# A change to a kernel

A Trainium2 kernel in Tile for eight cores. Each change is traced through the code before it is run; then its result is given, and at the end why.

## The inputs

From the reference program:

~~~python
D_MODEL = 1024
BATCH = 1
SEQ = 256
DEPTH = 2
MIX_WIDTH = D_MODEL
GM_HEADS = 4
GM_WIDTH = MIX_WIDTH // 2
GM_HEAD_DIM = GM_WIDTH // GM_HEADS
GM_CHUNK = 128
GLA_HEADS = 4
GLA_WIDTH = MIX_WIDTH - GM_WIDTH
GLA_DV = GLA_WIDTH // GLA_HEADS
GLA_KEY_WIDTH = GLA_WIDTH // 2
GLA_DK = GLA_KEY_WIDTH // GLA_HEADS
GLA_GATE_RANK = 16
GLA_TAU = 16.0
GLA_CHUNK = 64
IN_COLS = 2 * GM_WIDTH + 2 * GLA_KEY_WIDTH + 2 * GLA_WIDTH + GLA_GATE_RANK
D_FF = 2816
N_EXPERTS = 8
TOP_K = 2
D_FF_EXPERT = 3584
N_DENSE = (DEPTH + 1) // 2
N_MOE = DEPTH // 2
LN_EPS = 1e-5
RMS_EPS = 1e-6
DEEPNORM_ALPHA = (2 * DEPTH) ** 0.25
DEEPNORM_BETA = (8 * DEPTH) ** -0.25
kernel_name = 'hybrid_gmlp_gla_deepnorm_moe'
_drawn_inputs = setup_float32
def setup_float32(seed: int = 0) -> dict:
    key = jax.random.key(0)
    ks = jax.random.split(key, 22)
    nrm = jax.random.normal
    f32 = jnp.float32
    D = D_MODEL
    return {
        'x': nrm(ks[0], (BATCH, SEQ, D), f32),
        'w_in': nrm(ks[1], (DEPTH, D, IN_COLS), f32) * D ** -0.5,
        'gm_ws': nrm(ks[2], (DEPTH, GM_HEADS, GM_CHUNK, GM_CHUNK), f32) * GM_CHUNK ** -0.5,
        'gm_bs': 1.0 + 0.1 * nrm(ks[3], (DEPTH, GM_HEADS, GM_CHUNK), f32),
        'gm_ln_g': 1.0 + 0.1 * nrm(ks[4], (DEPTH, GM_WIDTH), f32),
        'gm_ln_b': 0.02 * nrm(ks[5], (DEPTH, GM_WIDTH), f32),
        'gla_wa2': nrm(ks[6], (DEPTH, GLA_GATE_RANK, GLA_KEY_WIDTH), f32) * GLA_GATE_RANK ** -0.5,
        'gla_ba': 0.1 * nrm(ks[7], (DEPTH, GLA_KEY_WIDTH), f32),
        'gla_norm_g': 1.0 + 0.1 * nrm(ks[8], (DEPTH, GLA_WIDTH), f32),
        'w_out': nrm(ks[9], (DEPTH, MIX_WIDTH, D), f32) * MIX_WIDTH ** -0.5 * DEEPNORM_BETA,
        'ln_mix_g': 1.0 + 0.1 * nrm(ks[10], (DEPTH, D), f32),
        'ln_mix_b': 0.02 * nrm(ks[11], (DEPTH, D), f32),
        'ffn_w_gate': nrm(ks[12], (N_DENSE, D, D_FF), f32) * D ** -0.5,
        'ffn_w_up': nrm(ks[13], (N_DENSE, D, D_FF), f32) * D ** -0.5,
        'ffn_w_down': nrm(ks[14], (N_DENSE, D_FF, D), f32) * D_FF ** -0.5 * DEEPNORM_BETA,
        'router_w': nrm(ks[15], (N_MOE, D, N_EXPERTS), f32) * D ** -0.5,
        'exp_w_gate': nrm(ks[16], (N_MOE, N_EXPERTS, D, D_FF_EXPERT), f32) * D ** -0.5,
        'exp_w_up': nrm(ks[17], (N_MOE, N_EXPERTS, D, D_FF_EXPERT), f32) * D ** -0.5,
        'exp_w_down': nrm(ks[18], (N_MOE, N_EXPERTS, D_FF_EXPERT, D), f32) * D_FF_EXPERT ** -0.5 * DEEPNORM_BETA,
        'ln_ffn_g': 1.0 + 0.1 * nrm(ks[19], (DEPTH, D), f32),
        'ln_ffn_b': 0.02 * nrm(ks[20], (DEPTH, D), f32),
    }
def setup_float32(seed=0):
    import zlib
    import numpy as np
    out = dict(_drawn_inputs(seed))
    spreads = {}
    factors = {'gm_ln_b': 8.0, 'gla_ba': 5.099}
    for name, (base, spread) in spreads.items():
        noise = np.random.default_rng([zlib.crc32(name.encode()), seed]).standard_normal(out[name].shape)
        drawn = base * np.exp(spread * noise) if base else spread * noise
        out[name] = __import__('jax').numpy.asarray(drawn.astype(out[name].dtype))
    for name, factor in factors.items():
        out[name] = (out[name] * factor).astype(out[name].dtype)
    return out
def setup_inputs():
    return {k: jnp.asarray(v).astype(jnp.bfloat16) for k, v in setup_float32(0).items()}
~~~

## The kernel

This version passes the check below. Parts that the changes do not touch are left out, as marked.

~~~python
import contextlib
import numpy as np
import concourse.bass as bass
import concourse.tile as tile
from concourse import mybir
BF = mybir.dt.bfloat16
F32 = mybir.dt.float32
U32 = mybir.dt.uint32
ALU = mybir.AluOpType
ACT = mybir.ActivationFunctionType
AX = mybir.AxisListType
ALPHA = float((2 * 2) ** 0.25)
H4 = ("core_b", "hbm")
ALL8 = ("core_a", "core_b", "hbm")
# ... lines 15 to 24 stand in the diff
        "gm_bs": (None, H4, None),
        "gm_ln_g": (None, H4),
        "gm_ln_b": (None, H4),
# ... lines 28 to 33 stand in the diff
        "exp_w_gate": (None, PAIR, None, "hbm"),
        "exp_w_up": (None, PAIR, None, "hbm"),
        "exp_w_down": (None, PAIR, "hbm", None),
    }
def kernel(tc, ins, outs):
    nc = tc.nc
    pid = nc.partition_id()
    hd = pid % 4
    ch = pid // 4
# ... lines 43 to 45 left out
    with st:
        const = st.enter_context(tc.tile_pool(name="const", bufs=1))
        act = st.enter_context(tc.tile_pool(name="act", bufs=1))
        ep = st.enter_context(tc.tile_pool(name="ep", bufs=EPB))
        wk = st.enter_context(tc.tile_pool(name="wk", bufs=1))
        pm = st.enter_context(tc.tile_pool(name="pm", bufs=8, space=bass.MemoryType.PSUM))
        def bank(name="bank"):
            return pm.tile([128, 512], F32, name=name, tag="bank")
        st.enter_context(tc.manual_schedule(engines={ET.Activation, ET.PE, ET.DVE, ET.SP}))
# ... lines 55 to 64 stand in the diff
            if depth is not None and len(bulk) >= depth:
                tc.add_manual_dep(d.ins, bulk[-depth].ins.name,
                                  mybir.DependencyInfo(mybir.DependencyClass.Sync, mybir.DependencyReason.DATA),
                                  reason="bounded number of loads in flight")
# ... lines 69 to 90 stand in the diff
        tab = const.tile([128, 4], F32, name="tab")
        vrA = const.tile([8, 128], BF, name="vrA")
        nc.vector.memset(vrA[:], 0.0)
        vrB = const.tile([64, 128], BF, name="vrB")
        wa2 = const.tile([16, 2, 64], BF, name="wa2")
        ws_sb = const.tile([128, 2, 128], BF, name="ws_sb")
# ... lines 97 to 120 stand in the diff
        fuA = etile("fuA")[:].rearrange("p (kb f) -> p kb f", kb=8)
        fB = etile("fB")[:].rearrange("p (kb f) -> p kb f", kb=8)
        fdA = etile("fdA")[:].rearrange("p (j d) -> p j d", j=2)
        fdB = etile("fdB")
        gs_, us_ = [ins[n][0].rearrange("(kb p) f -> p kb f", p=128) for n in ("ffn_w_gate", "ffn_w_up")]
        for t, src in ((fgA, gs_), (fuA, us_)):
            for k4 in (0, 4):
                load(t[:, k4:k4 + 4, :], src[:, k4:k4 + 4, 0:256], DEPTH_IF)
        load(fB[:, :, 0:96], gs_[:, :, 256:352], DEPTH_IF)
        load(fB[:, :, 96:192], us_[:, :, 256:352], DEPTH_IF)
# ... lines 131 to 141 stand in the diff
                t = etile("ed")[:].rearrange("p (j d) -> p j d", j=2)
                src = ins["exp_w_down"][0, e].rearrange("(j p) d -> p j d", p=128)
                for jj in range(2):
                    load(t[:, jj, :], src[:, 2 * c + jj, :], DEPTH_IF)
            else:
                t = etile("eg")[:].rearrange("p (kb f) -> p kb f", kb=8)
                src = ins["exp_w_gate" if kind == "g" else "exp_w_up"][0, e].rearrange("(kb p) f -> p kb f", p=128)
# ... lines 149 to 160 stand in the diff
        nc.vector.memset(zero_b[:], 0.0)
        ident_f = const.tile([128, 128], F32, name="ident_f")
        nc.gpsimd.affine_select(out=ident_f[:], in_=ones_f[:], pattern=[[1, 128]], compare_op=ALU.is_equal, fill=0.0, base=0, channel_multiplier=-1)
        ident = const.tile([128, 128], BF, name="ident")
        nc.vector.tensor_copy(ident[:], ident_f[:])
        triu = const.tile([128, 128], F32, name="triu")
        nc.gpsimd.affine_select(out=triu[:], in_=ones_f[:], pattern=[[1, 128]], compare_op=ALU.is_ge, fill=0.0, base=0, channel_multiplier=-1)
# ... lines 168 to 170 left out
        ones_b = const.tile([128, 128], BF, name="ones_b")
        nc.vector.memset(ones_b[:], 1.0)
        o1024 = const.tile([128, 128], BF, name="o1024")
        nc.vector.memset(o1024[:], 1.0 / 1024)
        o128 = const.tile([128, 128], BF, name="o128")
# ... lines 176 to 185 stand in the diff
            nc.scalar.activation(o, i, ACT.Ln, bias=epsc[:, which:which + 1])
            nc.scalar.activation(o, o, ACT.Exp, scale=-0.5)
        def warm(n):
            if n:
                p = bank("warm")
# ... lines 191 to 205 stand in the diff
            sem_i[0] += 1
            n = cc.remote_dma_broadcast_einops(dst, src, remote_sem=s, **pat)
            return lambda: cc.wait_inc(s, n, acquire=[dst])
        def a2a():
            ws = [xchg(recv[h][:], send[h][:], rearrange="R p S f -> S p R f") for h in range(2)]
            for w in ws:
                w()
        def ag(dst, src, pat):
            xchg(dst, src, repeat=pat)()
        warm(12)
        xT = act.tile([128, 8, 256], BF, name="xT", tag="B")
        for half in range(2):
            for q4 in range(2):
                p = bank("xtp")
                pb = p[:].bitcast(BF)
                for kb in range(4):
                    nc.tensor.transpose(pb[:, kb * 128:(kb + 1) * 128], xin[:, half, (q4 * 4 + kb) * 128:(q4 * 4 + kb + 1) * 128], ident[:])
                o = xT[:, q4 * 4:q4 * 4 + 4, half * 128:(half + 1) * 128]
                src = pb[:, 0:512].rearrange("p (kb t) -> p kb t", kb=4)
                if q4:
                    nc.vector.tensor_copy(o, src)
                else:
# ... lines 228 to 247 stand in the diff
            lo = hl[:, 1, :].rearrange("p (kb i) -> p kb i", i=32)
            nc.vector.tensor_scalar(hi, src, ALPHA, None, ALU.mult)
            nc.vector.scalar_tensor_tensor(lo, src, ALPHA, hi, ALU.mult, ALU.subtract)
            return hl
        wsT, scst = [], []
        def spatial_consts(l):
            p = bank("wsps")
            pb = p[:].bitcast(BF)
            nc.tensor.transpose(pb[:, 0:128], ws_sb[:, l, :], ident[:])
            w = const.tile([128, 128], BF, name=f"wsT{l}")
            nc.vector.tensor_tensor(w[:], pb[:, 0:128], triu[:], ALU.mult)
            wsT.append(w)
            p2 = bank("wsps2")
            nc.tensor.matmul(p2[:, 0:128], ones_b[0:1, :], lnb_row[0:1, l, :], start=True, stop=True)
            bt = const.tile([128, 128], BF, name=f"bt{l}")
            nc.vector.tensor_copy(bt[:], p2[:, 0:128])
            p3 = bank("wsps3")
            nc.tensor.matmul(p3[:, 0:128], bt[:], w[:], start=True, stop=False)
            nc.tensor.matmul(p3[:, 0:128], ones_b[0:1, :], bs_row[0:1, l, :], start=False, stop=True)
# ... lines 267 to 484 stand in the diff
        hT = [wk.tile([128, 256], BF, name=f"hT{j}") for j in range(3)]
        for j in range(3):
            m = 128 if j < 2 else 96
            pg, pu = bank("pg"), bank("pu")
# ... lines 489 to 497 left out
        table(LNEXP)
        wd = [bank(f"wd{i}") for i in range(4)]
        def fdown(b, js):
            for kb in (2 * b, 2 * b + 1):
                for j in js:
                    m = 128 if j < 2 else 96
# ... lines 504 to 516 stand in the diff
            if b < 2:
# ... lines 518 to 542 stand in the diff
        def route(xb, xn):
            table(SILU)
            lg = bank("lg")
            lg_sb = wk.tile([16, 2, 8], F32, name="lg_sb")
            xj = xn[:].rearrange("p kb (i j) -> p kb j i", j=2)
# ... lines 548 to 552 left out
            xbj = xb[:].rearrange("p kb (i j) -> p kb j i", j=2)
            for j, k0, k1, eng in ((1, 0, 5, nc.scalar.copy), (0, 0, 8, nc.vector.tensor_copy), (1, 5, 8, nc.vector.tensor_copy)):
                pb = bank("tokp")[:].bitcast(BF)
                for kb in range(k0, k1):
                    nc.tensor.transpose(pb[0:16, (kb - k0) * 128:(kb - k0 + 1) * 128], xbj[:, kb, j, :], ident[:])
                eng(xs[:, j, k0 * 128:k1 * 128], pb[0:16, 0:(k1 - k0) * 128])
# ... lines 559 to 565 stand in the diff
            for b in bs:
                nc.tensor.matmul(b[:], zero_b[:, 0:128], zero_b[:], start=True, stop=False, skip_group_check=True)
        lgf = lgx[:].rearrange("p (j e) -> p j e", e=8)
# ... lines 569 to 583 left out
        th = wk.tile([128, 2], F32, name="th")
# ... lines 585 to 657 left out
        def slots2(e, b, p):
            pb = p[:].bitcast(BF)
# ... lines 660 to 720 left out
        for b in range(4):
            scatter(1, b, gu[b])
            o = send[b // 2][:, :, (b % 2) * 64:(b % 2 + 1) * 64].rearrange("p s (k i j) -> p k j s i", k=2, j=2)
            src = gu[b][:].rearrange("p (k j s i) -> p k j s i", k=2, j=2, i=16)
            for k in range(2):
                if b % 2:
                    nc.vector.tensor_copy(o[:, k], src[:, k])
                else:
# ... lines 729 to 741 stand in the diff
~~~

## The check

Each version is built for the chip and then run in the instruction-level simulator with its race detector on. The run must end, and the outputs must be finite and agree with the reference within bounds. A version can fail by a data race, a semaphore race, a deadlock, NaN or inf, wrong values, a read of memory that it has not written, or a refusal by the build. The simulator fills memory that was never written with NaN and refuses most reads of bytes that still belong to an earlier tile. Tile gives a tile its slot at its first write; tiles of one tag take their slots in the order in which the code first writes them, while other ready work may be reordered; a deadlock over slots is found when the kernel is built.

## Change 1, to the kernel above

~~~diff
--- before.py
+++ after.py
@@ -15,10 +15,10 @@
 PAIR = ("core_a", "core_b")
 G = [list(range(8))]
 I32 = mybir.dt.int32
-EPB = 29
-DEPTH_IF = 3
-W_A2A = 8
-W_AG = 8
+EPB = 27
+DEPTH_IF = 4
+W_A2A = 10
+W_AG = 24
 def input_shard_spec():
     return {
         "gm_ws": (None, H4, None, None),
@@ -28,6 +28,7 @@
         "gla_wa2": (None, None, H4),
         "gla_ba": (None, H4),
         "gla_norm_g": (None, H4),
+        "w_out": (None, ALL8, None),
         "ffn_w_gate": (None, None, ALL8),
         "ffn_w_up": (None, None, ALL8),
         "ffn_w_down": (None, ALL8, None),
@@ -55,10 +56,9 @@
         GELU, LNEXP, SILU = "gelu_and_others", "natural_log_exp_and_others", "silu_and_others"
         def table(name):
             nc.scalar.preload_act_table_set(name)
-        table(GELU)
         xin = act.tile([128, 2, 1024], BF, name="xin", tag="A")
         nc.sync.dma_start(out=xin[:, 0, :], in_=ins["x"][0, 0:128, :])
-        nc.sync.dma_start(out=xin[:, 1, :], in_=ins["x"][0, bass.ds(ch * 128, 128), :])
+        nc.sync.dma_start(out=xin[:, 1, :], in_=ins["x"][0, 128:256, :])
         bulk = []
         def load(o, i, depth=None):
             d = nc.sync.dma_start(out=o, in_=i)
@@ -69,22 +69,20 @@
             bulk.append(d)
         def etile(name):
             return ep.tile([128, 2048], BF, name=name, tag="ew")
-        SECT = {"gv": (512, 128, 128, 0, 0), "a": (2560, 16, 0, 2, 128), "u": (0, 128, 128, 1, 0), "g": (2048, 128, 128, 1, 128),
-                "k": (1280, 64, 64, 2, 64), "v": (1536, 128, 128, 0, 128), "q": (1024, 64, 64, 2, 0)}
+        SECT = {"a": (2560, 16, 1, 128), "k": (hd * 64 + 1280, 64, 1, 64), "q": (hd * 64 + 1024, 64, 1, 0),
+                "s2": (hd * 128 + ch * 1024 + 512, 128, 0, 128), "s1": (hd * 128 + ch * 2048, 128, 0, 0)}
         def win_tiles(l):
-            return [etile(f"win{l}{i}")[:].rearrange("p (kb c) -> p kb c", kb=8) for i in range(3)]
+            return [etile(f"win{l}{i}")[:].rearrange("p (kb c) -> p kb c", kb=8) for i in range(2)]
         def load_sec(l, t, nm, depth=None):
-            off, w, mul, i, dst = SECT[nm]
-            src = ins["w_in"][l][:, bass.ds(hd * mul + off, w)] if mul else ins["w_in"][l][:, off:off + w]
+            off, w, i, dst = SECT[nm]
+            src = ins["w_in"][l][:, off:off + w] if isinstance(off, int) else ins["w_in"][l][:, bass.ds(off, w)]
             load(t[i][:, :, dst:dst + w], src.rearrange("(kb p) c -> p kb c", p=128), depth)
-        def load_wout(l, depth=None):
-            t = etile(f"wout{l}")[:].rearrange("p (i d) -> p i d", i=2)
-            for i in range(2):
-                load(t[:, i, :], ins["w_out"][l][bass.ds(hd * 128 + 512 * i, 128), :], depth)
+        def load_wout(l, t, depth=None):
+            t = t[:, l, :]
+            load(t, ins["w_out"][l], depth)
             return t
         tab_np = np.zeros((8, 128, 4), np.float32)
         for c in range(8):
-            tab_np[c, :, 0] = c // 4
             tab_np[c, :, 1] = 2 * (c // 2)
             tab_np[c, :, 2] = 2 * (c // 2) + 1
         tab_d = nc.inline_tensor(tab_np, name="core_tab")
@@ -97,24 +95,19 @@
         bs_row = const.tile([1, 2, 128], BF, name="bs_row")
         lnb_row = const.tile([1, 2, 128], BF, name="lnb_row")
         rw_sb = const.tile([128, 8, 8], BF, name="rw_sb")
-        nc.scalar.dma_start(out=vrA[4:6, 0:64], in_=ins["gla_ba"][:, :])
+        for h in range(2):
+            nc.scalar.dma_start(out=vrA[4:6, h * 64:h * 64 + 64], in_=ins["gla_ba"][:, :])
         nc.scalar.dma_start(out=wa2[:], in_=ins["gla_wa2"].rearrange("l r c -> r l c"))
+        nc.scalar.dma_start(out=vrA[2:4, :], in_=ins["gla_norm_g"][:, :])
         nc.scalar.dma_start(out=vrA[0:2, :], in_=ins["gm_ln_g"][:, :])
-        nc.scalar.dma_start(out=vrA[2:4, :], in_=ins["gla_norm_g"][:, :])
-        cmask = tab[:, 0:1]
         win = [win_tiles(0)]
-        load_sec(0, win[0], "gv")
-        load_sec(0, win[0], "a")
-        load_sec(0, win[0], "u")
+        for nm in SECT:
+            load_sec(0, win[0], nm)
+        wout_t = const.tile([128, 2, 1024], BF, name="wout")
+        wout = [load_wout(0, wout_t)]
         nc.sync.dma_start(out=ws_sb[:], in_=ins["gm_ws"].rearrange("l h t s -> t (l h) s"))
-        load_sec(0, win[0], "g")
         nc.sync.dma_start(out=bs_row[:], in_=ins["gm_bs"].rearrange("l h t -> h l t"))
         nc.sync.dma_start(out=lnb_row[:], in_=ins["gm_ln_b"].rearrange("(o l) c -> o l c", o=1))
-        load_sec(0, win[0], "k")
-        load_sec(0, win[0], "v")
-        load_sec(0, win[0], "q")
-        nc.sync.dma_start(out=tab[:], in_=tab_d[bass.ds(pid, 1), :, :].rearrange("o p f -> (o p) f"))
-        wout = [load_wout(0)]
         for i, nm in enumerate(["ln_mix_g", "ln_mix_b", "ln_ffn_g", "ln_ffn_b"]):
             nc.sync.dma_start(out=vrB[16 * i:16 * i + 16, :], in_=ins[nm].rearrange("l (kb p) -> (l kb) p", p=128))
         fgA = etile("fgA")[:].rearrange("p (kb f) -> p kb f", kb=8)
@@ -131,11 +124,12 @@
         for j in range(2):
             load(fdA[:, j, :], ins["ffn_w_down"][0][j * 128:j * 128 + 128, :], DEPTH_IF)
         load(fdB[0:96, 0:1024], ins["ffn_w_down"][0][256:352, :], DEPTH_IF)
+        nc.sync.dma_start(out=tab[:], in_=tab_d[bass.ds(pid, 1), :, :].rearrange("o p f -> (o p) f"))
         nc.sync.dma_start(out=rw_sb[:], in_=ins["router_w"][0].rearrange("(kb p) e -> p kb e", p=128))
         win.append(win_tiles(1))
         for nm in SECT:
             load_sec(1, win[1], nm, DEPTH_IF)
-        wout.append(load_wout(1, DEPTH_IF))
+        wout.append(load_wout(1, wout_t, DEPTH_IF))
         chunks = {}
         def load_chunk(e, kind, c):
             if kind == "d":
@@ -149,12 +143,15 @@
                 for k4 in (0, 4):
                     load(t[:, k4:k4 + 4, :], src[:, k4:k4 + 4, c * 256:(c + 1) * 256], DEPTH_IF)
             chunks[e, kind, c] = t
+        order = []
         for e in range(2):
             for c in range(7):
-                load_chunk(e, "g", c)
-                load_chunk(e, "u", c)
-            for c in range(7):
-                load_chunk(e, "d", c)
+                order += [(e, "g", c), (e, "u", c)]
+            order += [(e, "d", c) for c in range(7)]
+        def prefetch(n):
+            for _ in range(n):
+                load_chunk(*order.pop(0))
+        prefetch(EPB - 9)
         ones_f = const.tile([128, 128], F32, name="ones_f")
         nc.vector.memset(ones_f[:], 1.0)
         zero_b = const.tile([128, 512], BF, name="zero_b")
@@ -176,10 +173,14 @@
         nc.vector.memset(o128[:], 1.0 / 128)
         slot_f = const.tile([128, 256], F32, name="slot_f")
         nc.gpsimd.iota(slot_f[:], pattern=[[1, 256]], base=1, channel_multiplier=0, allow_small_or_imprecise_dtypes=True)
-        scanm = const.tile([64, 256], F32, name="scanm")
+        scanm = const.tile([128, 128], F32, name="scanm")
         nc.vector.memset(scanm[:], 1.0)
-        for c in (0, 128, 192):
+        for c in (0, 64):
             nc.vector.memset(scanm[:, c:c + 1], 0.0)
+        sc = const.tile([128, 2, 128], BF, name="sc")
+        nc.gpsimd.memset(sc[64:128, :, 0:64], 0.0)
+        kpT = const.tile([128, 128], BF, name="kpT")
+        nc.gpsimd.memset(kpT[:, 0:64], 0.0)
         slot_i = const.tile([128, 256], BF, name="slot_i")
         triu_b = const.tile([128, 128], BF, name="triu_b")
         def rsqrt(o, i, which):
@@ -191,15 +192,12 @@
                 for _ in range(n):
                     nc.tensor.matmul(p[:, 0:256], zero_b[:, 0:128], zero_b[:, 0:256], start=True, stop=True)
         send = [act.tile([128, 8, 128], BF, name=f"send{h}") for h in range(2)]
-        for h in range(2):
-            nc.gpsimd.memset(send[h][:], 0.0)
         recv = [act.tile([128, 8, 128], BF, name=f"recv{h}") for h in range(2)]
         xg = act.tile([128, 8, 256], BF, name="xg")
         xtok = act.tile([128, 2, 1024], BF, name="xtok")
         lgx = act.tile([128, 16], F32, name="lgx")
-        fin = nc.dram_tensor("fin", [256, 1024], BF)
         cc = st.enter_context(tc.collective(
-            replica_groups=G, sems=13, shared_outs=[recv[0][:], recv[1][:], xg[:], xtok[:], lgx[:], fin[:, :]]))
+            replica_groups=G, sems=13, shared_outs=[recv[0][:], recv[1][:], xg[:], xtok[:], lgx[:]]))
         sem_i = [0]
         def xchg(dst, src, **pat):
             s = cc.sems[sem_i[0]]
@@ -228,20 +226,22 @@
                     nc.scalar.copy(o, src)
         vecA = const.tile([128, 8], F32, name="vecA")
         vecB = const.tile([128, 64], F32, name="vecB")
+        lnx = const.tile([128, 8, 256], BF, name="lnx")
         def lnvec(i, l):
             return vecB[:, 16 * i + 8 * l:16 * i + 8 * l + 8]
-        ngh = const.tile([128, 2], F32, name="ngh")
         def consts_a():
             p = bank("vps")
             pb = p[:].bitcast(BF)
             nc.tensor.transpose(pb[:, 0:8], vrA[:], ident[0:8, 0:8])
             nc.vector.tensor_copy(vecA[:], pb[:, 0:8])
-            nc.vector.tensor_scalar(ngh[:], vecA[:, 2:4], 0.5, None, ALU.mult)
         def consts_b():
             p = bank("vps")
             pb = p[:].bitcast(BF)
             nc.tensor.transpose(pb[:, 0:64], vrB[:], ident[0:64, 0:64])
             nc.vector.tensor_copy(vecB[:], pb[:, 0:64])
+            for l in range(2):
+                for i in range(4):
+                    nc.gpsimd.tensor_copy(lnx[:, 2 * i + l, :].rearrange("p (kb t) -> p kb t", t=32), lnvec(i, l).unsqueeze(2).to_broadcast([128, 8, 32]))
         def residual(src):
             hl = act.tile([128, 2, 256], BF, name="hl", tag="hl")
             hi = hl[:, 0, :].rearrange("p (kb i) -> p kb i", i=32)
@@ -267,218 +267,234 @@
             c = const.tile([128, 128], F32, name=f"scst{l}")
             nc.vector.tensor_copy(c[:], p3[:, 0:128])
             scst.append(c)
-        def mixer(l, xo, xp):
-            w = win[l]
-            def sec(nm, kb):
-                _, n, _, i, o = SECT[nm]
-                return w[i][:, kb, o:o + n]
-            def proj(ps, nm, x):
-                for kb in range(8):
-                    nc.tensor.matmul(ps, sec(nm, kb), x(kb), start=(kb == 0), stop=(kb == 7))
-            def projt(ps, nm, x):
-                for kb in range(8):
-                    nc.tensor.matmul(ps, x(kb), sec(nm, kb), start=(kb == 0), stop=(kb == 7))
-            b4 = bank("b4")
-            gvp = b4[:, 0:128]
-            projt(gvp, "gv", xo)
-            gv = wk.tile([128, 128], F32, name="gv")
-            nc.scalar.activation(gv[:], gvp, ACT.Gelu)
-            b1 = bank("b1")
-            proj(b1[0:16, 128:256], "a", xo)
-            proj(b1[0:16, 0:128], "a", xp)
+        def out_proj(l, o):
+            for b in range(4):
+                p = bank(f"wd{b}")
+                for k in range(2):
+                    kb = 2 * b + k
+                    nc.tensor.matmul(p[:, k * 256:(k + 1) * 256], wout[l][:, kb * 128:(kb + 1) * 128], o[:], start=(k == 0), stop=(k == 1), skip_group_check=True)
+                to_send(b, p)
+        def to_send(b, p):
+            o = send[b // 2][:, :, (b % 2) * 64:(b % 2 + 1) * 64].rearrange("p s (k i) -> p k s i", i=32)
+            src = p[:].rearrange("p (k s i) -> p k s i", k=2, i=32)
+            if b % 2:
+                nc.vector.tensor_copy(o, src)
+            else:
+                nc.scalar.copy(o, src)
+        def proj(ps, l, nm, x):
+            _, n, i, o = SECT[nm]
+            for kb in range(8):
+                nc.tensor.matmul(ps, win[l][i][:, kb, o:o + n], x(kb), start=(kb == 0), stop=(kb == 7))
+        def projt(ps, l, nm, x):
+            _, n, i, o = SECT[nm]
+            for kb in range(8):
+                nc.tensor.matmul(ps, x(kb), win[l][i][:, kb, o:o + n], start=(kb == 0), stop=(kb == 7))
+        def gate_head(l, x, xc):
+            table(GELU)
+            bv = bank("bv")
+            for c in range(2):
+                projt(bv[:, c * 128:(c + 1) * 128], l, "s2", lambda kb: xc(kb, c))
+            gv = wk.tile([128, 2, 128], F32, name="gv", tag="T1")
+            nc.scalar.activation(gv[:].rearrange("p c t -> p (c t)"), bv[:, 0:256], ACT.Gelu)
+            bu = bank("bu")
+            proj(bu[:, 0:256], l, "s1", x)
+            ug = wk.tile([128, 256], F32, name="ug", tag="T2")
+            nc.scalar.activation(ug[:], bu[:, 0:256], ACT.Gelu)
+            table(LNEXP)
+            mv = wk.tile([128, 2, 2], F32, name="mv")
+            for c in range(2):
+                stt = wk.tile([128, 6], F32, name=f"stt{c}")
+                nc.vector.bn_stats(stt[:], gv[:, c, :])
+                nc.vector.bn_aggr(mv[:, c, :], stt[:])
+            rs = wk.tile([128, 2], F32, name="rs")
+            rsqrt(rs[:], mv[:, :, 1], 0)
+            spatial_consts(l)
+            vh = wk.tile([128, 2, 128], BF, name="vh", tag="T5")
+            bs = bank("bs")
+            for c in range(2):
+                nc.vector.tensor_scalar(vh[:, c, :], gv[:, c, :], mv[:, c, 0:1], rs[:, c:c + 1], ALU.subtract, ALU.mult)
+                nc.tensor.matmul(bs[:, c * 128:(c + 1) * 128], vh[:, c, :], wsT[l][:], start=True, stop=True)
+            sp = wk.tile([128, 2, 128], F32, name="sp", tag="T3")
+            nc.vector.scalar_tensor_tensor(sp[:], bs[:, 0:256].rearrange("p (c t) -> p c t", c=2), vecA[:, l:l + 1],
+                                           scst[l][:].unsqueeze(1).to_broadcast([128, 2, 128]), ALU.mult, ALU.add)
+            oa = wk.tile([128, 256], BF, name="oa", tag="T4")
+            nc.vector.tensor_tensor(oa[:], sp[:].rearrange("p c t -> p (c t)"), ug[:], ALU.mult)
+            warm(8)
+            out_proj(l, oa)
+        def attention_head(l, x, xm, xc):
+            table(LNEXP)
+            ba_ = bank("ba")
+            proj(ba_[0:16, 0:256], l, "a", x)
             a_sb = wk.tile([16, 256], BF, name="a_sb")
-            nc.vector.tensor_copy(a_sb[:], b1[0:16, 0:256])
-            if l == 0:
-                consts_a()
-            b12 = bank("b12")
-            uT = b12[:, 0:128]
-            proj(uT, "u", xo)
-            ug = wk.tile([128, 128], F32, name="ug")
-            nc.scalar.activation(ug[:], uT, ACT.Gelu)
+            nc.vector.tensor_copy(a_sb[:], ba_[0:16, 0:256])
+            bk = bank("bk")
+            for c in range(2):
+                proj(bk[64 * c:64 * c + 64, 0:128], l, "k", lambda kb: xm(kb, c))
             bz = bank("bz")
-            zT = bz[0:64, 0:256]
-            nc.tensor.matmul(zT, wa2[:, l, :], a_sb[:], start=True, stop=True)
-            b11 = bank("b11")
-            gT = b11[:, 0:128]
-            proj(gT, "g", xo)
-            tg = wk.tile([128, 128], F32, name="tg")
-            nc.scalar.activation(tg[:], gT, ACT.Tanh, scale=0.5)
-            table(LNEXP)
-            stt = wk.tile([128, 6], F32, name="stt")
-            nc.vector.bn_stats(stt[:], gv[:])
-            mv = wk.tile([128, 2], F32, name="mv")
-            nc.vector.bn_aggr(mv[:], stt[:])
-            ba = vecA[0:64, 4 + l:5 + l]
-            t1 = wk.tile([64, 256], F32, name="t1")
-            nc.scalar.activation(t1[:], zT, ACT.Abs, bias=ba)
+            for c in range(2):
+                nc.tensor.matmul(bz[64 * c:64 * c + 64, 0:128], wa2[:, l, :], a_sb[:, c * 128:(c + 1) * 128], start=True, stop=True)
+            ba = vecA[:, 4 + l:5 + l]
+            t1 = wk.tile([128, 128], F32, name="t1")
+            nc.scalar.activation(t1[:], bz[:, 0:128], ACT.Abs, bias=ba)
             nc.scalar.activation(t1[:], t1[:], ACT.Exp, scale=-1.0)
             nc.scalar.activation(t1[:], t1[:], ACT.Ln, bias=1.0)
-            if l == 0:
-                spatial_consts(0)
-            sg = wk.tile([128, 128], F32, name="sg")
-            nc.vector.scalar_tensor_tensor(sg[:], tg[:], 1.0, gT, ALU.add, ALU.mult)
-            mz = wk.tile([64, 256], F32, name="mz")
-            nc.vector.tensor_scalar(mz[:], zT, ba, 0.0, ALU.add, ALU.min)
+            mz = wk.tile([128, 128], F32, name="mz")
+            nc.vector.tensor_scalar(mz[:], bz[:, 0:128], ba, 0.0, ALU.add, ALU.min)
             nc.vector.tensor_tensor(mz[:], mz[:], t1[:], ALU.subtract)
-            bc = wk.tile([64, 256], F32, name="bc")
+            bc = wk.tile([128, 128], F32, name="bc")
             nc.vector.tensor_tensor_scan(bc[:], scanm[:], mz[:], 0.0, ALU.mult, ALU.add)
-            rs = wk.tile([128, 1], F32, name="rs")
-            rsqrt(rs[:], mv[:, 1:2], 0)
-            b2 = bank("b2")
-            kT = b2[0:64, 0:256]
-            proj(kT[:, 128:256], "k", xo)
-            proj(kT[:, 0:128], "k", xp)
-            b5 = bank("b5")
-            projt(b5[:, 0:128], "v", xo)
-            projt(b5[:, 128:256], "v", xp)
-            v_sb = wk.tile([128, 128], BF, name="v_sb")
-            vp_sb = wk.tile([128, 128], BF, name="vp_sb")
             bq = bank("bq")
-            qT = bq[0:64, 0:128]
-            proj(qT, "q", xo)
+            for c in range(2):
+                proj(bq[64 * c:64 * c + 64, 0:128], l, "q", lambda kb: xm(kb, c))
+            bv = bank("bv")
+            for c in range(2):
+                projt(bv[:, c * 128:(c + 1) * 128], l, "s2", lambda kb: xc(kb, c))
+            bg = bank("bg")
+            gT = bg[:, 0:256]
+            proj(gT, l, "s1", x)
             i16 = 1.0 / 16
-            last = wk.tile([64, 2], F32, name="last")
-            nc.vector.tensor_scalar(last[:, 0:1], bc[:, 127:128], i16, None, ALU.mult)
-            nc.vector.tensor_scalar(last[:, 1:2], bc[:, 191:192], i16, None, ALU.mult)
-            e1 = wk.tile([64, 128], F32, name="e1")
-            e2 = wk.tile([64, 128], F32, name="e2")
-            e3 = wk.tile([64, 128], F32, name="e3")
-            e4 = wk.tile([64, 64], F32, name="e4")
-            nc.scalar.activation(e1[:], bc[:, 128:256], ACT.Exp, scale=i16)
-            nc.scalar.activation(e2[:], bc[:, 128:256], ACT.Exp, scale=-i16)
-            nc.scalar.activation(e3[:], bc[:, 0:128], ACT.Exp, scale=-i16, bias=last[:, 0:1])
-            nc.scalar.activation(e4[:], bc[:, 128:192], ACT.Exp, scale=-i16, bias=last[:, 1:2])
-            nc.scalar.copy(v_sb[:], b5[:, 0:128])
-            nc.scalar.copy(vp_sb[:], b5[:, 128:256])
-            vh = wk.tile([128, 128], BF, name="vh")
-            nc.vector.tensor_scalar(vh[:], gv[:], mv[:, 0:1], rs[:], ALU.subtract, ALU.mult)
-            qc = wk.tile([64, 128], BF, name="qc")
-            nc.vector.scalar_tensor_tensor(qc[:], qT, 0.125, e1[:], ALU.mult, ALU.mult)
-            kA = wk.tile([64, 64], BF, name="kA")
-            kcat = wk.tile([64, 128], BF, name="kcat")
+            e1 = wk.tile([128, 128], F32, name="e1")
+            e2 = wk.tile([128, 128], F32, name="e2")
+            nc.scalar.activation(e2[:], bc[:], ACT.Exp, scale=-i16)
+            nc.scalar.activation(e1[:], bc[:], ACT.Exp, scale=i16)
+            v_sb = wk.tile([128, 2, 128], BF, name="v_sb")
+            nc.scalar.copy(v_sb[:].rearrange("p c t -> p (c t)"), bv[:, 0:256])
+            kA = wk.tile([128, 64], BF, name="kA")
+            kcat = wk.tile([128, 128], BF, name="kcat")
             kp = wk.tile([64, 128], BF, name="kp")
-            qs = wk.tile([64, 128], BF, name="qs")
-            nc.vector.tensor_tensor(kA[:], kT[:, 128:192], e2[:, 0:64], ALU.mult)
-            nc.vector.scalar_tensor_tensor(kp[:], kT[:, 0:128], cmask[0:64, :], e3[:], ALU.mult, ALU.mult)
-            nc.vector.tensor_tensor(kcat[:, 64:128], kT[:, 192:256], e2[:, 64:128], ALU.mult)
-            nc.vector.tensor_tensor(kcat[:, 0:64], kT[:, 128:192], e4[:], ALU.mult)
-            b13 = bank("b13")
-            nc.tensor.matmul(b13[:, 0:128], vh[:], wsT[l][:], start=True, stop=True)
-            b6 = bank("b6")
-            sA = b6[0:64, 0:64]
-            sB = b6[:, 64:128]
-            nc.tensor.matmul(sA, kA[:], qc[:, 0:64], start=True, stop=True)
-            b7 = bank("b7")
-            b7b = b7[:].bitcast(BF)
-            nc.tensor.transpose(b7b[:, 0:64], kp[:], ident[0:64, 0:64])
-            nc.tensor.matmul(sB, kcat[:], qc[:, 64:128], start=True, stop=True)
-            kpT = wk.tile([128, 64], BF, name="kpT")
-            nc.scalar.copy(kpT[:], b7b[:, 0:64])
-            sc = wk.tile([128, 128], BF, name="sc")
-            nc.gpsimd.memset(sc[64:128, 0:64], 0.0)
-            nc.vector.tensor_tensor(sc[0:64, 0:64], sA, triu[0:64, 0:64], ALU.mult)
-            nc.vector.tensor_tensor(sc[:, 64:128], sB, triu[:, 64:128], ALU.mult)
-            nc.vector.tensor_copy(qs[:, 0:64], qc[:, 0:64])
-            nc.vector.tensor_scalar(qs[:, 64:128], qc[:, 64:128], e1[:, 63:64], None, ALU.mult)
-            b8 = bank("b8")
-            nc.tensor.matmul(b8[0:64, 0:128], kpT[:], vp_sb[:], start=True, stop=True)
-            s_sb = wk.tile([64, 128], BF, name="s_sb")
-            nc.scalar.copy(s_sb[:], b8[0:64, 0:128])
-            b9 = bank("b9")
-            oT = b9[:, 0:128]
-            nc.tensor.matmul(oT, v_sb[:], sc[:], start=True, stop=False)
-            nc.tensor.matmul(oT, s_sb[:], qs[:], start=False, stop=True)
-            o2 = wk.tile([128, 128], BF, name="o2")
+            qd = wk.tile([128, 128], BF, name="qd")
+            qs = wk.tile([128, 64], BF, name="qs")
+            el = wk.tile([64, 1], F32, name="el")
+            nc.vector.tensor_tensor(kA[:], bk[:, 0:64], e2[:, 0:64], ALU.mult)
+            nc.vector.scalar_tensor_tensor(qd[:], bq[:, 0:128], 0.125, e1[:], ALU.mult, ALU.mult)
+            nc.vector.scalar_tensor_tensor(kp[:, 64:128], bk[0:64, 64:128], e1[0:64, 127:128], e2[0:64, 64:128], ALU.mult, ALU.mult)
+            nc.vector.tensor_tensor(el[:], e1[0:64, 63:64], e1[0:64, 127:128], ALU.mult)
+            nc.vector.scalar_tensor_tensor(kp[:, 0:64], bk[0:64, 0:64], el[:], e2[0:64, 0:64], ALU.mult, ALU.mult)
+            nc.vector.tensor_tensor(kcat[:, 64:128], bk[:, 64:128], e2[:, 64:128], ALU.mult)
+            nc.vector.scalar_tensor_tensor(kcat[:, 0:64], bk[:, 0:64], e1[:, 63:64], e2[:, 0:64], ALU.mult, ALU.mult)
+            bs = bank("bs")
+            bs2 = bank("bs2")
+            for c in range(2):
+                r = slice(64 * c, 64 * c + 64)
+                nc.tensor.matmul(bs[0:64, c * 64:(c + 1) * 64], kA[r, :], qd[r, 0:64], start=True, stop=True)
+            bt = bank("bt")
+            btb = bt[:].bitcast(BF)
+            nc.tensor.transpose(btb[:, 0:64], kp[:], ident[0:64, 0:64])
+            nc.scalar.copy(kpT[:, 64:128], btb[:, 0:64])
+            for c in range(2):
+                r = slice(64 * c, 64 * c + 64)
+                nc.tensor.matmul(bs2[:, c * 64:(c + 1) * 64], kcat[r, :], qd[r, 64:128], start=True, stop=True)
+            nc.vector.tensor_tensor(sc[0:64, :, 0:64], bs[0:64, 0:128].rearrange("p (c t) -> p c t", c=2),
+                                    triu[0:64, 0:64].unsqueeze(1).to_broadcast([64, 2, 64]), ALU.mult)
+            nc.vector.tensor_tensor(sc[:, :, 64:128], bs2[:, 0:128].rearrange("p (c t) -> p c t", c=2),
+                                    triu[:, 64:128].unsqueeze(1).to_broadcast([128, 2, 64]), ALU.mult)
+            nc.vector.tensor_scalar(qs[64:128, :], qd[64:128, 64:128], e1[64:128, 63:64], None, ALU.mult)
+            bS = bank("bS")
+            nc.tensor.matmul(bS[:, 0:128], kpT[:], v_sb[:, 0, :], start=True, stop=True)
+            s_sb = wk.tile([128, 128], BF, name="s_sb")
+            nc.scalar.copy(s_sb[64:128, :], bS[64:128, 0:128])
+            bo = bank("bo")
+            oT = bo[:, 0:256]
+            nc.tensor.matmul(bo[:, 0:128], v_sb[:, 0, :], sc[:, 0, :], start=True, stop=False, skip_group_check=True)
+            nc.tensor.matmul(bo[:, 128:256], v_sb[:, 1, :], sc[:, 1, :], start=False, stop=False, skip_group_check=True)
+            nc.tensor.matmul(bo[:, 128:192], s_sb[64:128, :], qd[64:128, 0:64], start=False, stop=False, skip_group_check=True)
+            nc.tensor.matmul(bo[:, 192:256], s_sb[64:128, :], qs[64:128, :], start=False, stop=True, skip_group_check=True)
+            gc = wk.tile([128, 256], F32, name="gc", tag="T1")
+            nc.vector.tensor_scalar(gc[:], gT, -80.0, None, ALU.max)
+            sgm = wk.tile([128, 256], F32, name="sgm", tag="T2")
+            o2 = wk.tile([128, 256], BF, name="o2", tag="T5")
             nc.scalar.activation(o2[:], oT, ACT.Square)
-            sp = wk.tile([128, 128], F32, name="sp")
-            nc.vector.scalar_tensor_tensor(sp[:], b13[:, 0:128], vecA[:, l:l + 1], scst[l][:], ALU.mult, ALU.add)
-            oa = wk.tile([128, 128], BF, name="oa")
-            nc.vector.tensor_tensor(oa[:], sp[:], ug[:], ALU.mult)
-            wd = [bank(f"wd{i}") for i in range(2)]
-            def wdst(kb):
-                return wd[kb // 4][:, (kb % 4) * 128:(kb % 4 + 1) * 128]
+            nc.scalar.activation(sgm[:], gc[:], ACT.Exp, scale=-1.0)
+            nc.scalar.activation(sgm[:], sgm[:], ACT.Ln, bias=1.0)
             b10 = bank("b10")
-            nc.tensor.matmul(b10[:, 0:128], o128[:], o2[:], start=True, stop=True)
-            rms = wk.tile([128, 128], F32, name="rms")
-            rsqrt(rms[:], b10[:, 0:128], 1)
-            og = wk.tile([128, 128], F32, name="og")
-            nc.vector.scalar_tensor_tensor(og[:], oT, ngh[:, l:l + 1], sg[:], ALU.mult, ALU.mult)
-            ob = wk.tile([128, 128], BF, name="ob")
+            nc.tensor.matmul(b10[:, 0:256], o128[:], o2[:], start=True, stop=True)
+            warm(8)
+            nc.scalar.activation(sgm[:], sgm[:], ACT.Exp, scale=-1.0)
+            rms = wk.tile([128, 256], F32, name="rms", tag="T3")
+            rsqrt(rms[:], b10[:, 0:256], 1)
+            nc.vector.tensor_tensor(sgm[:], sgm[:], gT, ALU.mult)
+            og = wk.tile([128, 256], F32, name="og")
+            nc.vector.scalar_tensor_tensor(og[:], oT, vecA[:, 2 + l:3 + l], sgm[:], ALU.mult, ALU.mult)
+            ob = wk.tile([128, 256], BF, name="ob", tag="T4")
             nc.vector.tensor_tensor(ob[:], og[:], rms[:], ALU.mult)
-            for kb in range(8):
-                nc.tensor.matmul(wdst(kb), wout[l][:, 0, kb * 128:(kb + 1) * 128], oa[:], start=(kb % 4 == 0), stop=False, skip_group_check=True)
-            for kb in range(8):
-                nc.tensor.matmul(wdst(kb), wout[l][:, 1, kb * 128:(kb + 1) * 128], ob[:], start=False, stop=True, skip_group_check=True)
-            for hf in range(2):
-                src = wd[hf][:].rearrange("p (kb s i) -> p s kb i", kb=4, s=4)
-                dst = send[hf][:, bass.ds(ch * 4, 4), :].rearrange("p s (kb i) -> p s kb i", i=32)
-                if hf == 0:
-                    nc.vector.tensor_copy(dst, src)
+            out_proj(l, ob)
+        def mixer(l, x, xm, xc):
+            with tc.If(pid < 4) as cmp:
+                gate_head(l, x, xc)
+            with cmp.Else():
+                attention_head(l, x, xm, xc)
+        def norm(hl, gi, l, emit, kind="x"):
+            y = [bank(f"ysum{h}") for h in range(2)]
+            for h in range(2):
+                for i in range(2):
+                    nc.tensor.matmul(y[h][:, 0:128], ident[:], hl[:, i, h * 128:(h + 1) * 128], start=(i == 0), stop=False)
+            cp = [wk.tile([128, 4, 32], BF, name=f"cp{h}") for h in range(2)]
+            sq = [wk.tile([128, 4, 32], BF, name=f"sq{h}") for h in range(2)]
+            yv = [y[h][:, 0:128].rearrange("p (kb i) -> p kb i", i=32) for h in range(2)]
+            s1, s2 = bank("mean"), bank("msq")
+            def stat(s, t, h):
+                for kb in range(4):
+                    nc.tensor.matmul(s[:, 0:32], o1024[:], t[:, kb, :], start=(h == 0 and kb == 0), stop=(h == 1 and kb == 3))
+            for h in range(2):
+                for r in range(8):
+                    nc.tensor.matmul(y[h][:, 0:128], ident[:], recv[h][:, r, :], start=False, stop=(r == 7))
+                if h == 0:
+                    nc.vector.tensor_copy(cp[h][:], yv[h])
                 else:
-                    nc.scalar.copy(dst, src)
-        def norm(hl, mixed, gi, l, emit, fp32_first=False, last=False):
-            n = 4 if mixed else 8
-            y, zz = [], []
+                    nc.scalar.copy(cp[h][:], yv[h])
+                nc.vector.tensor_tensor(sq[h][:], cp[h][:], cp[h][:], ALU.mult)
             for h in range(2):
-                y.append(bank(f"ysum{h}"))
+                stat(s1, cp[h], h)
             for h in range(2):
-                o = y[h][:, 0:128]
-                for i in range(2):
-                    nc.tensor.matmul(o, ident[:], hl[:, i, h * 128:(h + 1) * 128], start=(i == 0), stop=False)
-            for h in range(2):
-                o = y[h][:, 0:128]
-                for r in range(n):
-                    src = recv[h][:, bass.ds(ch * 4 + r, 1), :].rearrange("p o f -> p (o f)") if mixed else recv[h][:, r, :]
-                    nc.tensor.matmul(o, ident[:], src, start=False, stop=(r == n - 1))
-            s = bank("stat")
-            for h in range(2):
-                yv = y[h][:, 0:128].rearrange("p (kb i) -> p kb i", i=32)
-                t = wk.tile([128, 4, 2, 32], BF, name=f"zz{h}")
-                if h == 0:
-                    nc.vector.tensor_copy(t[:, :, 0, :], yv)
-                    nc.vector.tensor_tensor(t[:, :, 1, :], yv, t[:, :, 0, :], ALU.mult)
-                else:
-                    nc.scalar.activation(t[:, :, 1, :], yv, ACT.Square)
-                    nc.scalar.copy(t[:, :, 0, :], yv)
-                for kb in range(4):
-                    nc.tensor.matmul(s[:, 0:64], o1024[:], t[:, kb, :, :].rearrange("p a i -> p (a i)"), start=(h == 0 and kb == 0), stop=(h == 1 and kb == 3))
+                stat(s2, sq[h], h)
+            ms = wk.tile([128, 32], F32, name="ms")
+            nc.vector.tensor_copy(ms[:], s1[:, 0:32])
             var = wk.tile([128, 32], F32, name="var")
-            ms = wk.tile([128, 32], F32, name="ms")
-            nc.vector.tensor_copy(ms[:], s[:, 0:32])
             nc.vector.scalar_tensor_tensor(var[:], ms[:], -1.0, ms[:], ALU.mult, ALU.mult)
-            nc.vector.tensor_tensor(var[:], s[:, 32:64], var[:], ALU.add)
+            nc.vector.tensor_tensor(var[:], s2[:, 0:32], var[:], ALU.add)
             rsqrt(var[:], var[:], 0)
-            z = wk.tile([128, 8, 32], F32, name="z")
-            for h in range(2):
-                yv = y[h][:, 0:128].rearrange("p (kb i) -> p kb i", i=32)
-                nc.vector.tensor_tensor(z[:, 4 * h:4 * h + 4, :], yv, ms[:].unsqueeze(1).to_broadcast([128, 4, 32]), ALU.subtract)
             g_b = lnvec(gi, l).unsqueeze(2).to_broadcast([128, 8, 32])
             b_b = lnvec(gi + 1, l).unsqueeze(2).to_broadcast([128, 8, 32])
-            nc.vector.tensor_tensor(z[:], z[:], g_b, ALU.mult)
-            nc.vector.tensor_tensor(z[:], z[:], var[:].unsqueeze(1).to_broadcast([128, 8, 32]), ALU.mult)
+            v_b = var[:].unsqueeze(1).to_broadcast([128, 8, 32])
+            m_b = ms[:].unsqueeze(1).to_broadcast([128, 4, 32])
             xb = act.tile([128, 8, 32], BF, name="xb", tag="xb")
-            if last:
-                nc.vector.tensor_tensor(xb[:], z[:], b_b, ALU.add)
+            def full(o):
+                z = wk.tile([128, 8, 32], F32, name="z")
+                for h in range(2):
+                    nc.vector.tensor_tensor(z[:, 4 * h:4 * h + 4, :], yv[h], m_b, ALU.subtract)
+                nc.vector.tensor_tensor(z[:], z[:], g_b, ALU.mult)
+                nc.vector.tensor_tensor(z[:], z[:], v_b, ALU.mult)
+                nc.vector.tensor_tensor(o, z[:], b_b, ALU.add)
+            if kind == "last":
+                full(xb[:])
                 emit(xb)
                 return None
             xn = act.tile([128, 8, 32], F32, name="xn", tag="xn")
-            if fp32_first:
-                nc.vector.tensor_tensor(xn[:], z[:], b_b, ALU.add)
+            if kind == "router":
+                full(xn[:])
                 nc.scalar.copy(xb[:], xn[:])
                 emit(xb, xn)
             else:
-                nc.vector.tensor_tensor(xb[:], z[:], b_b, ALU.add)
+                zb = wk.tile([128, 8, 32], BF, name="zb")
+                zf = zb[:].rearrange("p kb i -> p (kb i)")
+                for h in range(2):
+                    nc.vector.tensor_tensor(zb[:, 4 * h:4 * h + 4, :], yv[h], m_b, ALU.subtract)
+                nc.vector.tensor_tensor(zf, zf, lnx[:, 2 * gi + l, :], ALU.mult)
+                nc.vector.tensor_tensor(zb[:], zb[:], v_b, ALU.mult)
+                nc.vector.tensor_tensor(xb[:].rearrange("p kb i -> p (kb i)"), zf, lnx[:, 2 * gi + 2 + l, :], ALU.add)
                 emit(xb)
-                nc.vector.tensor_tensor(xn[:], z[:], b_b, ALU.add)
+                full(xn[:])
             return residual(xn[:])
         def ag_x(xb):
             ag(xg[:], xb[:].rearrange("p kb i -> p (kb i)"), "R p f -> S p R f")
-        mixer(0, lambda kb: xT[:, kb, 128:256], lambda kb: xT[:, kb, 0:128])
-        hl = residual(xT[:, :, bass.ds(hd * 32 + 128, 32)])
+        consts_a()
+        mixer(0, lambda kb: xT[:, kb, :], *2 * (lambda kb, c: xT[:, kb, c * 128:(c + 1) * 128],))
+        prefetch(2)
+        hl = residual(xT[:, :, bass.ds(pid * 32, 32)])
         a2a()
         consts_b()
         warm(W_A2A)
-        hl = norm(hl, True, 0, 0, ag_x)
+        hl = norm(hl, 0, 0, ag_x)
         table(SILU)
         warm(W_AG)
         xv = xg[:].rearrange("p r (kb i) -> p r kb i", i=32)
@@ -504,13 +520,6 @@
                     wt = fdA[:, j, kb * 128:(kb + 1) * 128] if j < 2 else fdB[0:96, kb * 128:(kb + 1) * 128]
                     nc.tensor.matmul(wd[b][:, (kb % 2) * 256:(kb % 2 + 1) * 256], wt, hT[j][0:m, :],
                                      start=(j == 0 and kb % 2 == 0), stop=(j == 2), skip_group_check=True)
-        def fsend(b):
-            o = send[b // 2][:, :, (b % 2) * 64:(b % 2 + 1) * 64].rearrange("p s (k i) -> p k s i", i=32)
-            src = wd[b][:].rearrange("p (k s i) -> p k s i", k=2, i=32)
-            if b % 2:
-                nc.vector.tensor_copy(o, src)
-            else:
-                nc.scalar.copy(o, src)
         fdown(0, (0, 1))
         fdown(1, (0, 1))
         for b in range(4):
@@ -518,25 +527,22 @@
                 fdown(b, (2,))
             else:
                 fdown(b, (0, 1, 2))
-            fsend(b)
+            to_send(b, wd[b])
         a2a()
         warm(W_A2A)
-        hl = norm(hl, False, 2, 0, ag_x)
-        spatial_consts(1)
-        table(GELU)
+        prefetch(5)
+        hl = norm(hl, 2, 0, ag_x)
         nc.vector.tensor_copy(slot_i[:], slot_f[:])
         nc.vector.tensor_copy(triu_b[:], triu[:])
         rw_f = const.tile([128, 8, 8], F32, name="rw_f")
         nc.vector.tensor_copy(rw_f[:], rw_sb[:])
+        warm(W_AG)
+        xh = [act.tile([128, 4, 256], BF, name=f"xh{h}", tag="AB"[h]) for h in range(2)]
         for h in range(2):
-            nc.gpsimd.memset(send[h][:], 0.0)
-        warm(W_AG)
-        xT = act.tile([128, 8, 256], BF, name="xT", tag="B")
-        xv1 = xg[:].rearrange("p r (kb i) -> p kb r i", i=32)
-        nc.vector.tensor_copy(xT[:, :, 128:256].rearrange("p kb (r i) -> p kb r i", i=32), xv1[:, :, bass.ds(ch * 4, 4), :])
-        xTp = act.tile([128, 8, 128], BF, name="xTp", tag="A")
-        nc.scalar.copy(xTp[:].rearrange("p kb (r i) -> p kb r i", i=32), xv1[:, :, 0:4, :])
-        mixer(1, lambda kb: xT[:, kb, 128:256], lambda kb: xTp[:, kb, :])
+            for k in range(4):
+                nc.gpsimd.tensor_copy(xh[h][:, k, :].rearrange("p (r i) -> p r i", i=32), xv[:, :, 4 * h + k, :])
+        mixer(1, lambda kb: xv[:, :, kb, :], lambda kb, c: xv[:, 4 * c:4 * c + 4, kb, :], lambda kb, c: xh[kb // 4][:, kb % 4, c * 128:(c + 1) * 128])
+        prefetch(len(order))
         a2a()
         warm(W_A2A)
         xs = act.tile([16, 2, 1024], BF, name="xs", tag="xs")
@@ -559,7 +565,7 @@
             w2 = xchg(xtok[:].rearrange("p j f -> p (j f)"), xs[:].rearrange("p j f -> p (j f)"), repeat="R p f -> S (R p) f")
             w1()
             w2()
-        hl = norm(hl, True, 0, 1, route, fp32_first=True)
+        hl = norm(hl, 0, 1, route, "router")
         gu = [bank(f"gu{i}") for i in range(4)]
         yd = [bank(f"yd{i}") for i in range(4)]
         def clear(bs):
@@ -729,13 +735,18 @@
                     nc.scalar.copy(o[:, k], src[:, k])
         a2a()
         warm(W_A2A)
-        fs = act.tile([32, 1024], BF, name="fs", tag="xs")
-        def finish(xb):
-            for k0, k1, eng in ((0, 4, nc.scalar.copy), (4, 8, nc.vector.tensor_copy)):
+        fs = act.tile([16, 2, 1024], BF, name="fs", tag="xs")
+        def to_tokens(xb, o):
+            xbj = xb[:].rearrange("p kb (i j) -> p kb j i", j=2)
+            for j, k0, k1, eng in ((1, 0, 5, nc.scalar.copy), (0, 0, 8, nc.vector.tensor_copy), (1, 5, 8, nc.vector.tensor_copy)):
                 pb = bank("tokp")[:].bitcast(BF)
                 for kb in range(k0, k1):
-                    nc.tensor.transpose(pb[0:32, (kb - k0) * 128:(kb - k0 + 1) * 128], xb[:, kb, :], ident[:])
-                eng(fs[:, k0 * 128:k1 * 128], pb[0:32, 0:(k1 - k0) * 128])
-            ag(fin[:, :], fs[:], "R p f -> S (R p) f")
-        norm(hl, False, 2, 1, finish, last=True)
-        nc.sync.dma_start(out=out[0], in_=fin[:, :])
+                    nc.tensor.transpose(pb[0:16, (kb - k0) * 128:(kb - k0 + 1) * 128], xbj[:, kb, j, :], ident[:])
+                eng(o[:, j, k0 * 128:k1 * 128], pb[0:16, 0:(k1 - k0) * 128])
+        def finish(xb):
+            to_tokens(xb, fs)
+            ag(xtok[:].rearrange("p j f -> p (j f)"), fs[:].rearrange("p j f -> p (j f)"), "R p f -> S (R p) f")
+        norm(hl, 2, 1, finish, "last")
+        ov = out[0].rearrange("(p j) d -> p j d", j=2)
+        for i, eng in ((0, nc.sync), (1, nc.scalar)):
+            eng.dma_start(out=ov[64 * i:64 * i + 64], in_=xtok[64 * i:64 * i + 64, :, :])
~~~

### Trace

1. Hunks in order.
   - Constants: `EPB` 29→27, `DEPTH_IF` 3→4, longer warm counts. `w_out` becomes sharded over `ALL8`.
   - `xin` half 1 is now tokens 128:256 on every core.
   - `SECT`, `win_tiles` (2 slots) and `load_wout` (a const tile) are rewritten.
   - `vrA` rows 4:6 are loaded twice. The `tab` DMA moves later and loses column 0.
   - Chunk loads become `prefetch` calls.
   - `scanm` becomes [128,128]. `sc` and `kpT` become consts.
   - `fin` and the `send` memsets go. `lnx` is new.
   - `mixer` becomes `tc.If(pid < 4)` with `gate_head`, else `attention_head`.
   - `norm` is rewritten. Layer 1 uses `xv` and `xh`.
   - The output goes through `xtok`.

2. Input sections. With ch=0, `s2` starts at hd*128+512 (gv) and `s1` at hd*128 (u). With ch=1 they start at 1536 (v) and 2048 (g). k starts at 1280+hd*64, q at 1024+hd*64, and `a` at 2560, 16 wide. Tile 0 holds 0:128 and 128:256; tile 1 holds q 0:64, k 64:128, a 128:144, with no overlap. `w_out` has 128 rows per core. Gate head hd needs rows hd*128 and attention head hd needs 512+hd*128, both pid*128. `H4` already matches hd, so core_a as the major axis gives that row.

3. Slots of tag "ew". Win0 takes 2, the ffn 5 and win1 2, which is 9. `prefetch(EPB - 9)` loads 18, filling 27. `prefetch(2)` follows mixer 0 and takes win0's slots. `prefetch(5)` follows the ffn and takes its 5. That is 25 of 42 chunks; the last 17 follow mixer 1, whose win1 frees 2, and then wait for expert work. Is a load emitted before the reader that frees its slot? Among printed lines, each early call stands behind those readers. The expert loop is left out.

4. First writers. `vrA` is cleared before its DMAs, and `consts_a()` now precedes the mixer, so `vecA[:, 4 + l]` is valid on 128 partitions. `s_sb` is written and read only at 64:128. `kpT[:, 0:64]` and `sc[64:128, :, 0:64]` are zeroed before the branch and never overwritten there. All of `send` is written by `to_send`, b=0..3, 64 columns each over 8 destinations, so its lost memset is covered. `tab` columns 1 and 2 still arrive, and `cmask` is gone.

5. Attention arithmetic. `scanm` resets at columns 0 and 64. `kcat[:, 0:64]` is scaled by `e1[:, 63:64]`, the first half's whole decay. `kp` carries `el` (both halves) or `e1[0:64, 127:128]` to the end of chunk 0. `kpT[:, 64:128]` puts the state on partitions 64:128, beside chunk 1's `qd[64:128, 0:64]` and `qs`. The gate `sgm` is exp(-ln(1+exp(-g))) times g, which is silu; `ngh` with its half is no longer needed.

6. PSUM bits. In `out_proj`, k=0 has start and clears its bank. k=1 has no start and writes columns 256:512 with clear bits, so it overwrites. In `bo`, the first matmul starts on 0:128, the second overwrites 128:256, and the last two add there. `bk` and `bz` write partitions 0:64 for c=0 and 64:128 for c=1. These are different column tiles on disjoint quadrants of one bank, where the Trainium skill's PSUM page permits simultaneous writes.

7. Do the score matmuls keep that separation? The first loop is `nc.tensor.matmul(bs[0:64, c * 64:(c + 1) * 64], kA[r, :], qd[r, 0:64], ...)` with `r = slice(64 * c, 64 * c + 64)`.
   - c=0 contracts SBUF partitions 0:64, so it uses row tile 0.
   - c=1 contracts partitions 64:128, so it uses row tile 64.
   - Both outputs are partitions 0:64 of one bank, at columns 0:64 and 64:128. Disjoint columns do not separate a bank.
   The PSUM page says different row tiles may not access one bank at once, that software must keep them apart, and that such a pair into one bank × quadrant raises a collision at four or more columns. Here there are 64.

8. Does anything stand between the two? They are adjacent in the loop, and both operands are ready at once: `kA` and `qd` are each one DVE instruction over 128 partitions. No matmul on the full array lies between. Tile gives two TensorE instructions in one bank queue order only, which does not cover row tiles. TensorE order also does not help: the tensor-engine page has matmuls of distinct row groups starting about 4 ns apart and running concurrently, with only their start and end order kept. The suspicion stands.

9. The same holds for `bs2`: `kcat[r, :]` against `qd[r, 64:128]` writes all 128 partitions of one bank for both c, again back to back, with K=64 on row tiles 0 and 64. Splitting `bs` from `bs2` separates the column halves, not the row tiles. The removed code kept `kA`, `kcat` and `qc` on partitions 0:64, so it had one row tile and no such pair.

10. The `bo` tail: `s_sb[64:128, :]` is on row tile 64, but its predecessors are K=128 and occupy those rows too, and the last two share one row tile. No pair of disjoint row tiles arises.

11. `norm`: `s1` and `s2` each start once and accumulate eight matmuls. `lnx` index 2*i+l matches the reads 2*gi+l and 2*gi+2+l. `nc.gpsimd.tensor_copy` there and for `xh` touches only SBUF. The bf16 path feeds x to the next block, while `full(xn[:])` keeps fp32 for the residual, so only a small rounding risk remains.

12. Output: `xtok[p, j]` has p = R*16+i, so its token is 2p+j, which matches `"(p j) d -> p j d"`. A peer's last write to `xtok` follows an a2a from every core, which each sends after its expert work.

13. Weighing: layout, slots, initialisation and flags close. The row-tile pairs in `bs` and `bs2` occur on cores 4 to 7 in the first layer, with nothing ordering their bank accesses. The forecast is a PSUM bank conflict in `attention_head`, first at `bs`. The doubt is whether the simulator's detector models row tiles running concurrently.

Verdict before the run: it fails with a data race (chance of passing: 35 in 100).

### Result

The version failed with a data race.

~~~text
concourse.bass_interp.WorkerRaceCondition: Worker process crashed during simulation: 5 (exit code 1), 6 (exit code 1), 7 (exit code 1), 8 (exit code 1)
Worker 5 raised bass_rust.PsumBankConflict: PSUM bank conflict (core 4): PE WRITE(bs_508) and the earlier PE WRITE(bs_508) both use PSUM bank 4, partitions 0-31, and nothing orders them: the earlier instruction is PE instruction #192 and engine PE is only synchronized with PE instructions through #142. PSUM collision: two Tensor Engine matmuls from different row tiles (stationary operands at SBUF partitions 0 and 64, tiling mode 64x64) write the same PSUM bank quadrant (partitions 0-63 and 0-63) without ordering. The PE array runs different row tiles of one tiling mode concurrently; on trn2 th [cut]
Prior Instruction I-510 :  PE Matmult wait:S[DVE_88]>=21 out=[dt.float32@bs_508_set:[[512, 64], [1, 64]]] in=[dt.bfloat16@qd_498_set:[[128, 64], [1, 64]], dt.bfloat16@kA_495_set:[[64, 64], [1, 64]]] start_tensor_calc=True stop_tensor_calc=True tile_size=(64, 64) tile_position=(0, 0) ldweights=False  layer=timed_kernel
Current Instruction I-511 :  PE Matmult out=[dt.float32@bs_508_set+64:[[512, 64], [1, 64]]] in=[dt.bfloat16@qd_498_set+8192:[[128, 64], [1, 64]], dt.bfloat16@kA_495_set+4096:[[64, 64], [1, 64]]] start_tensor_calc=True stop_tensor_calc=True tile_size=(64, 64) tile_position=(64, 0) ldweights=False  update:S[PE_88]+=5 layer=timed_kernel
Prior Instruction Traceback:
File "kernel.py", line 491, in kernel
mixer(0, lambda kb: xT[:, kb, :], *2 * (lambda kb, c: xT[:, kb, c * 128:(c + 1) * 128],))
File "kernel.py", line 425, in mixer
attention_head(l, x, xm, xc)
File "kernel.py", line 379, in attention_head
nc.tensor.matmul(bs[0:64, c * 64:(c + 1) * 64], kA[r, :], qd[r, 0:64], start=True, stop=True)
Curren
~~~

## Trying a fix

Steps 7 to 9 found it. I-510 (`tile_position=(0, 0)`) and I-511 (`(64, 0)`) are the c=0 and c=1 writes to `bs_508`, in bank 4 on core 4. `bs2` has the same pair. Each `c` needs its own bank, with both score blocks of one row tile sharing it.

~~~diff
--- before.py
+++ after.py
@@ -373,9 +373,8 @@
             nc.vector.tensor_tensor(kcat[:, 64:128], bk[:, 64:128], e2[:, 64:128], ALU.mult)
             nc.vector.scalar_tensor_tensor(kcat[:, 0:64], bk[:, 0:64], e1[:, 63:64], e2[:, 0:64], ALU.mult, ALU.mult)
-            bs = bank("bs")
-            bs2 = bank("bs2")
+            bs = [bank(f"bs{c}") for c in range(2)]
             for c in range(2):
                 r = slice(64 * c, 64 * c + 64)
-                nc.tensor.matmul(bs[0:64, c * 64:(c + 1) * 64], kA[r, :], qd[r, 0:64], start=True, stop=True)
+                nc.tensor.matmul(bs[c][0:64, 0:64], kA[r, :], qd[r, 0:64], start=True, stop=True)
             bt = bank("bt")
             btb = bt[:].bitcast(BF)
@@ -384,9 +383,8 @@
             for c in range(2):
                 r = slice(64 * c, 64 * c + 64)
-                nc.tensor.matmul(bs2[:, c * 64:(c + 1) * 64], kcat[r, :], qd[r, 64:128], start=True, stop=True)
-            nc.vector.tensor_tensor(sc[0:64, :, 0:64], bs[0:64, 0:128].rearrange("p (c t) -> p c t", c=2),
-                                    triu[0:64, 0:64].unsqueeze(1).to_broadcast([64, 2, 64]), ALU.mult)
-            nc.vector.tensor_tensor(sc[:, :, 64:128], bs2[:, 0:128].rearrange("p (c t) -> p c t", c=2),
-                                    triu[:, 64:128].unsqueeze(1).to_broadcast([128, 2, 64]), ALU.mult)
+                nc.tensor.matmul(bs[c][:, 64:128], kcat[r, :], qd[r, 64:128], start=True, stop=True)
+            for c in range(2):
+                nc.vector.tensor_tensor(sc[0:64, c, 0:64], bs[c][0:64, 0:64], triu[0:64, 0:64], ALU.mult)
+                nc.vector.tensor_tensor(sc[:, c, 64:128], bs[c][:, 64:128], triu[:, 64:128], ALU.mult)
             nc.vector.tensor_scalar(qs[64:128, :], qd[64:128, 64:128], e1[64:128, 63:64], None, ALU.mult)
             bS = bank("bS")
~~~

Each bank now takes scores from one row tile only, so queue order suffices. Its second start clears accumulation bits, not the finished columns 0:64. The tile count stays at two, so slot pressure in `pm` does not grow. The four masks cover the same elements of `sc`. The remaining risk is a second fault behind the first: the `bo` tail, the new branch, the chunk slots or the reuse of `xtok`. A pass is more likely than not. Chance of passing: 70 in 100.

The patched version passed the check.

The pass confirms that parting the two row tiles into two banks ends the conflict; the patched version was not run on a chip. The patch cures the fault and keeps the two-half packing. It gives up masking the `kA` scores while the `kcat` scores of the same `c` are written, as they now share a bank, and turns two masks into four. Four score banks, one per matmul, would also part the row tiles. No run tested the `kcat` half alone.

## Why change 1 failed

The rule is in the Trainium skill's PSUM page and in the message alike: two row tiles of one tiling mode must not write one bank × quadrant unordered, and disjoint columns do not help. Before the change the key and query operands lay on partitions 0:64 only, one row tile, for which queue order was enough. A chip would be harmed too: the page reports error 1004 at four or more columns per matmul, and here there are 64.

The trace in hindsight. The forecast was right. Step 7 decided it, naming the very pair of writes that was reported, and step 8 gave the reason why nothing orders them.

Step 10 holds for the `bo` tail, which the patched version leaves as it was and which passed. The result settles step 13's doubt: the detector does model row tiles running concurrently.

Step 9's `bs2` pair was not reached in the failing run; the patched version parts it as well. Step 3 rested on the left-out expert loop, and the pass bears out its slot order.

To carry over. When a change puts matmuls of one tiling mode on different row tiles, as with two K=64 matmuls on SBUF partitions 0:64 and 64:128, check that their outputs share no PSUM bank × quadrant unless something orders them; different columns of one bank and TensorE issue order are not enough.
